# A change to a kernel

A Trainium2 kernel in raw Bass. Each change is traced through the code before it is run; then its result is given, and at the end why.

## The inputs

From the reference program:

~~~python
D_MODEL = 2048
BATCH = 1
SEQ = 256
DEPTH = 1
GRID_W = 64
CTX_LEN = 256
Q_BLOCK = 128
HEAD_DIM = 128
BRANCH_W = 512
N_BRANCHES = 4
MIX_W = N_BRANCHES * BRANCH_W
A_HEADS = 4
A_KV_HEADS = 2
B_HEADS = 4
NA_KH = 8
NA_KW = 16
C_HEADS = 4
C_KV_HEADS = 2
WINDOW = 128
D_HEADS = 4
MLA_KV_RANK = 512
MLA_NOPE = 128
MLA_ROPE = 64
MLA_V = 128
MLA_QK = MLA_NOPE + MLA_ROPE
ROPE_THETA = 10000.0
EPS = 1e-6
IN_SPLITS = (
    A_HEADS * HEAD_DIM, A_KV_HEADS * HEAD_DIM, A_KV_HEADS * HEAD_DIM, BRANCH_W,
    B_HEADS * HEAD_DIM, B_HEADS * HEAD_DIM, B_HEADS * HEAD_DIM, BRANCH_W,
    C_HEADS * HEAD_DIM, C_KV_HEADS * HEAD_DIM, C_KV_HEADS * HEAD_DIM, BRANCH_W,
    D_HEADS * MLA_QK, MLA_KV_RANK, MLA_ROPE, BRANCH_W,
)
IN_COLS = sum(IN_SPLITS)
PLE_DIM = 256
SSM_HEAD_DIM = 64
SSM_INNER = D_MODEL
SSM_HEADS = SSM_INNER // SSM_HEAD_DIM
SSM_GROUPS = 4
SSM_STATE = 128
SSM_CONV = 4
SSM_CHUNK = 128
SSM_HPG = SSM_HEADS // SSM_GROUPS
ATT_HEAD_DIM = 64
FFN_CONV = 3
def setup_inputs(seed=0):
    out = dict(first_inputs(seed))
    for name, value in second_inputs(seed + 1).items():
        if name != "x":
            out[name + "_2"] = value
    return out
def setup_inputs(seed=0):
    import zlib
    import numpy as np
    out = dict(_drawn_inputs(seed))
    spreads = {}
    factors = {'ctx': 3.539,
     'norm_g': 8.0,
     'b_ada': 8.0,
     'a_q_g': 8.0,
     'a_k_g': 8.0,
     'b_q_g': 8.0,
     'b_k_g': 8.0,
     'b_rpb': 8.0,
     'c_q_g': 8.0,
     'c_k_g': 8.0,
     'c_sink': 8.0,
     'd_q_g': 8.0,
     'd_k_g': 8.0,
     'd_kv_g': 8.0,
     'd_w_uk': 6.962,
     'attn_norm_g_2': 3.142,
     'conv_b_2': 28.072,
     'd_skip_2': 200.0,
     'ssm_norm_g_2': 37.776,
     'q_norm_g_2': 67.683,
     'k_norm_g_2': 8.0,
     'sinks_2': 200.0,
     'ffn_norm_g_2': 13.317,
     'ffn_conv_b_2': 13.267,
     'ple_norm_g_2': 200.0,
     'ple_post_g_2': 200.0}
    for name, (base, spread) in spreads.items():
        noise = np.random.default_rng([zlib.crc32(name.encode()), seed]).standard_normal(out[name].shape)
        drawn = base * np.exp(spread * noise) if base else spread * noise
        out[name] = __import__('jax').numpy.asarray(drawn.astype(out[name].dtype))
    for name, factor in factors.items():
        out[name] = (out[name] * factor).astype(out[name].dtype)
    return out
~~~

## The kernel

This version passes the check below. Parts that the changes do not touch are left out, as marked.

~~~python
from contextlib import ExitStack
import numpy as np
import concourse.bass as bass
from concourse import mybir
F32 = mybir.dt.float32
FR = mybir.dt.float32r
I32 = mybir.dt.int32
ALU = mybir.AluOpType
ACT = mybir.ActivationFunctionType
AX = mybir.AxisListType.X
P = 128
D = 2048
NT = 2
# ... lines 14 to 24 left out
JOBS1 = [(512, 512, 4, 0), (0, 512, 2, None), (1024, 512, 2, None),
# ... lines 26 to 28 left out
PCW = 2624
JOBS2 = ([(5152, 512, "T"), (5120, 32, "N")] + [(c, 512, "T") for c in range(5664, 8224, 512)]
         + [(c, 512, "F") for c in range(2048, 5120, 512)] + [(c, 512, "T") for c in range(0, 2048, 512)])
# ... lines 32 to 34 left out
def shape_constants():
# ... lines 36 to 46 left out
    for off, n in ((K_ROPEH, 64), (K_ROPER, 32)):
        f = n // 2
        inv = (np.float32(10000.0) ** (-np.arange(f, dtype=np.float32) / np.float32(f))).astype(np.float32)
        for t in range(NT):
# ... lines 51 to 53 left out
            c[:, off + 2 * n * t:off + 2 * n * t + n] = np.cos(ang)
            c[:, off + 2 * n * t + n:off + 2 * n * (t + 1)] = np.sin(ang)
# ... lines 56 to 77 left out
def build(nc, a, out):
    ctx = ExitStack()
    with ctx:
# ... lines 81 to 89 left out
        XH, XL = XHL[:, 0, :], XHL[:, 1, :]
        TMP = at("tmp", 51032, [P, 2, 512])
# ... lines 92 to 107 left out
        PX = at("px", 35840, [P, NT, IN1])
        PC = at("pc", 20480, [P, NT, PCW])
        RPB = [PX[0:64, h // 2, 2560 + 896 * (h % 2):3456 + 896 * (h % 2)].rearrange("p (r c) -> p r c", r=7)
               for h in range(4)]
        SQ = at("sq1", 49792, [P, 1024])
        RT = at("rope_tmp", 25728, [P, 4, 384])
# ... lines 114 to 124 left out
        RTAB = at("rope_tab", 51800, [P, 256])
# ... lines 126 to 134 left out
        Z = at("z", 12288, [P, NT, D])
# ... lines 136 to 173 left out
        PXH, PXL = at("p_hi", 49152, [P, 512], FR), at("p_lo", 49664, [P, 512], FR)
# ... lines 175 to 177 left out
        bank = [ctx.enter_context(nc.psum_tensor(f"bank{i}", [P, 512], F32)) for i in range(8)]
# ... lines 179 to 200 left out
        evac = sem("evac")
# ... lines 202 to 209 left out
        sc_done = sem("scores_done")
# ... lines 211 to 219 left out
        ht_copied = sem("heads_t_copied")
# ... lines 221 to 261 left out
        N_IN1, J_IN1 = 0, 8
        N_KV, J_KV = N_IN1 + 15 * 8, J_IN1 + 15
        N_O1, J_O1 = N_KV + 4, J_KV + 2
# ... lines 265 to 273 left out
        def banks_of(j):
            return bank[0:4] if j % 2 == 0 else bank[4:8]
# ... lines 276 to 283 left out
        def kv_banks(j):
            return banks_of(j + 1)
# ... lines 286 to 305 left out
        def tiles_of(phase):
            if phase == "in1":
                return [[(a["w_in"], 256 * g, 2, c, w) for g in range(8)] for c, w, _, _ in JOBS1]
            if phase == "kv":
                return [[(a[x], 256 * g, 2, 0, 512) for g in range(2)] for x in ("d_w_uk", "d_w_uv")]
            if phase == "o1":
                return [[(a["w_out"], 256 * g, 2, c, 512) for g in range(8)] for c in range(0, D, 512)]
            if phase == "in2":
                return [[(a["w_in_2"], 0, 16, c, w)] if w == 32 else
                        [(a["w_in_2"], 256 * g, 2, c, w) for g in range(8)] for c, w, _ in JOBS2]
            if phase == "o2":
                return [[(a["w_out_2"], 256 * g, 2, c, 512) for g in range(16)] for c in range(0, D, 512)]
            if phase == "dn":
                return [[(a["w_down_2"], 256 * g, 2, c, 512) for g in range(22)] for c in range(0, D, 512)]
            if phase == "pp":
                return [[(a["w_ple_proj_2"], 0, 2, c, 512)] for c in range(0, D, 512)]
            if phase == "pg":
# ... lines 323 to 327 left out
        for n, (jj, g) in enumerate(IN1_ORDER):
            TILES.append(floats(IN1_T[jj][g]))
            if g == 7:
                LAST[n] = J_IN1 + jj
        for first, jobs in ((N_KV, KV_T), (N_O1, O1_T),
# ... lines 333 to 335 left out
            for job in jobs:
                TILES.extend(floats(t) for t in job)
                LAST[len(TILES) - 1] = J_IN1 + len(LAST)
        assert N_END == len(TILES)
        QKV_JOBS = {1: "A", 4: "B", 8: "C"}
        GATE_JOBS = {2: "A", 6: "B", 9: "C"}
# ... lines 342 to 346 left out
        KVH = {"A": 2, "B": 4, "C": 2, "D": 4}
        COL = {"A": A0, "B": B0, "C": C0, "D": D0}
        PCC = {"A": 0, "B": 512, "C": 1536, "D": 2048}
        OCOL = {"A": 0, "B": 512, "C": 1024, "D": 1536}
        GCOL = {"A": 1024, "B": 3072, "C": 4608, "D": DG}
        SSQ = {"A": 48, "B": 96, "C": 136, "D": 72}
# ... lines 353 to 356 left out
        def kd(tt):
            return PX[:, tt % 2, 768 * (tt // 2):768 * (tt // 2) + 768].rearrange("p (h d) -> p h d", h=4)
        def vd(tt):
            return PX[:, tt, CKV:CKV + 512] if tt < 2 else PC[:, tt - 2, 2048:2560]
        def value1(m, h, blk):
# ... lines 362 to 364 left out
            if blk < 2:
                return PC[:, blk, PCC[m] + KVH[m] * P + j * P:PCC[m] + KVH[m] * P + (j + 1) * P]
            c = COL[m] + 512 + KVH[m] * P + j * P
            return PX[:, blk - 2, c:c + P]
        def key_rows(m, j, blk, lo, n):
            if m == "D":
                return kd((blk + 2) % 4)[:, j, lo:lo + n]
            if blk < 2:
                return PC[:, blk, PCC[m] + j * P + lo:PCC[m] + j * P + lo + n]
            c = COL[m] + 512 + j * P + lo
            return PX[:, blk - 2, c:c + n]
        def query_rows(m, h, t, lo, n):
            hd = 192 if m == "D" else P
            c = COL[m] + h * hd + lo
            return PX[:, t, c:c + n]
        QTS = {"A": QT, "B": QT, "C": QTR, "D": QTD}
# ... lines 381 to 385 left out
        def key_group(m, j, lo, n, dst):
            return [key_rows(m, j, blk, lo, n) for blk in range(4)], dst
# ... lines 388 to 430 left out
        ROUNDS = {
# ... lines 432 to 434 left out
            R_KV: [([PX[:, t, CKV + k * P:CKV + (k + 1) * P] for t in range(NT)]
                    + [PC[:, t, 2048 + k * P:2048 + (k + 1) * P] for t in range(NT)],
# ... lines 437 to 445 left out
        def _(sp):
            def load(n, dst, src, slot, first=False):
                if not first:
                    sp.wait_ge(lo_ready, n - (RING - 1))
                sp.dma_start(dst, src).then_inc(w_in[slot], 16)
# ... lines 451 to 474 left out
            for n in range(6, N_KV):
# ... lines 476 to 479 left out
            for first, jobs in ((N_KV, KV_T), (N_O1, O1_T), (N_IN2, IN2_T), (N_O2, O2_T), (N_PP, PP_T)):
# ... lines 481 to 502 left out
        def _(g):
# ... lines 504 to 509 left out
            def roots(col, n, size, ready=None):
# ... lines 511 to 516 left out
                own(nc.gpsimd.tensor_scalar(s, s, 1.0 / size, EPS, ALU.mult, ALU.add))
# ... lines 518 to 521 left out
            def roots_h():
# ... lines 523 to 525 left out
                own(nc.gpsimd.tensor_tensor(v[:, :, 0:2], v[:, :, 0:2], v[:, :, 2:4], ALU.add))
                s = ST[:, 40:42]
                own(nc.gpsimd.tensor_tensor(s.rearrange("p (t j) -> p t j", j=1), v[:, :, 0:1], v[:, :, 1:2], ALU.add))
                own(nc.gpsimd.tensor_scalar(s, s, 1.0 / D, EPS, ALU.mult, ALU.add))
# ... lines 530 to 539 left out
            own(nc.gpsimd.tensor_scalar(ST[:, 32:34], ST[:, 32:34], 1.0 / D, EPS, ALU.mult, ALU.add))
# ... lines 541 to 547 left out
            g.dma_start(RTAB[:, :], a["const"][:, K_ROPEH:K_ROPEH + 256]).then_inc(s_tabh, 16)
            own(nc.gpsimd.memset(PX[0:64, :, 2560:4352], 0.0))
# ... lines 550 to 552 left out
            g.dma_start(rpb_dram.rearrange("p (t c) -> p t c", t=NT), PX[0:64, :, 2560:4352]).then_inc(s_rpb, 16)
            roots(SSQ["A"], 16, P)
            roots(SSQ["B"], 24, P)
# ... lines 556 to 565 left out
            own(nc.gpsimd.tensor_scalar(dq, dq, 1.0 / 192, EPS, ALU.mult, ALU.add))
            nc.gpsimd.tensor_tensor(dq, dq, half[:, 0:8], ALU.pow).then_inc(s_dqr, 1)
            roots(36, 4, 512)
            g.wait_ge(tile_used, N_KV)
# ... lines 570 to 613 left out
        def _(act):
# ... lines 615 to 623 left out
            def copy(dst, src):
                return nc.scalar.activation(dst, src, ACT.Copy)
            def phase(first, end, copy_out, later=None, moving=None, begin=None):
                for n in range(begin or first + 2, end + 2):
                    if moving is not None and n - 2 - first < len(ROUNDS[moving]):
                        one_round(moving, n - 2 - first)
                    split(n)
                    if n - 2 in LAST:
                        act.wait_ge(tile_used, n - 1)
                        copy_out(LAST[n - 2])
                    for back in range(3, 14):
                        if later and n - back in LAST and n - back >= first:
                            later(LAST[n - back], back)
# ... lines 637 to 639 left out
            def one_round(first, k):
                r, (_, pieces, place) = first + k, ROUNDS[first][k]
                act.wait_ge(tr, r + 1)
                if pieces[0][3] is not None and r % 2 == 1:
                    if r >= 2:
                        act.wait_ge(xl_ready, r - 1)
                    for c0, c1, scale, shift in pieces:
                        ins = nc.scalar.activation(TMP[:, 1, c0:c1], round_bank(r)[:, c0:c1], ACT.Identity, scale=scale,
                                                   bias=shift)
                    own(ins)
                    copy(XH[:, place:place + 512], TMP[:, 1, :]).then_inc(xh_ready, 1)
                    return
                for c0, c1, scale, shift in pieces:
                    dst, src = (PXH if first == R_PP else XH)[:, place + c0:place + c1], round_bank(r)[:, c0:c1]
                    if scale is None:
                        ins = copy(dst, src)
                    elif shift is None:
                        ins = nc.scalar.activation(dst, src, ACT.Copy, scale=scale)
                    else:
                        ins = nc.scalar.activation(dst, src, ACT.Identity, scale=scale, bias=shift)
# ... lines 660 to 669 stand in the diff
                        if t == 0 or k < 3:
                            own(ins)
                    if k == 3:
                        ins.then_inc(sums, 1)
                return f
            def groups(first, todo, b0=6):
                for k, (src, dst) in enumerate(todo, first):
                    act.wait_ge(ht, k + 1)
                    n = dst.shape[0]
                    b = bank[b0 + k % 2][0:n, :]
                    if len(dst.shape) == 3:
                        b = b.rearrange("p (a c) -> p a c", a=dst.shape[1])
                    copy(dst, b).then_inc(ht_copied, 1)
            def prob(u, s_of, width, nh, sink, buf):
                act.wait_ge(nm_ready, u + 1)
                if u >= 2:
                    act.wait_ge(pt_done, u - 1)
                for i in range(nh):
                    ins = nc.scalar.activation(buf[:, u % 2, i * width:(i + 1) * width],
                                               score_bank(u)[:, i * width:(i + 1) * width], ACT.Exp,
# ... lines 690 to 739 left out
            split(8)
            def out_in1(j):
                c, w, nt, pc = JOBS1[j - J_IN1]
                if j == J_IN1:
                    act.wait_ge(s_modc, 4)
                if j == J_IN1 + 5:
                    act.wait_ge(s_rpb, 16)
                if j == J_IN1 + 10:
                    act.wait_ge(s_gcols, 1)
                for tt in range(nt):
                    dst = PX[:, tt, c:c + w] if tt < NT else PC[:, tt - NT, pc:pc + w]
                    ins = copy(dst, banks_of(j)[tt][:, 0:w])
                ins.then_inc(evac, 1)
            def gate_exp(m, k):
                act.wait_ge(sums, k)
                nc.scalar.activation(SQ[:, :].rearrange("p (t n) -> p t n", t=NT),
                                     PX[:, :, GCOL[m]:GCOL[m] + 512], ACT.Tanh, scale=0.5).then_inc(se_exp, 1)
            def later_in1(j, back):
                m = GATE_JOBS.get(j - J_IN1)
# ... lines 759 to 765 stand in the diff
            def attend1(first, end, begun=False):
                if not begun:
                    prob1(first)
                for u in range(first, end):
                    if u + 1 < end:
                        prob1(u + 1)
                    copy_pt(u, PT)
                    if 2 <= u <= 5:
                        one_round(R_KV, u - 2)
                    if u == 6:
                        gate_exp("D", 5)
                    for k in GROUPS_AT.get(u, ()):
                        groups(k, GROUPS1[k:k + 1])
            groups(0, GROUPS1[0:4])
            attend1(0, 8)
            def out_kv(j):
                if j == J_KV:
                    act.wait_ge(o_done, 8)
                    for tt in range(4):
                        ins = copy(kd(tt)[:, :, 0:P], kv_banks(j)[tt][:, :].rearrange("p (h d) -> p h d", h=4))
                else:
                    for tt in range(2, 4):
                        ins = copy(vd(tt), kv_banks(j)[tt][:, :])
                ins.then_inc(evac, 1)
            def later_kv(j, back):
                if j == J_KV and back == 3:
                    groups(4, GROUPS1[4:10], 2)
            phase(N_KV, N_O1 - 1, out_kv, later_kv)
# ... lines 794 to 796 left out
            out_kv(J_KV + 1)
# ... lines 798 to 807 left out
            phase(N_O1, N_IN2, gate_rows, later_o1, R_O1)
            job_squares(J_O1, JUNK)(J_O1 + 3, 3)
            def out_in2(j):
                c, w, kind = JOBS2[j - J_IN2]
                b = banks_of(j)
                if j == J_IN2:
                    act.wait_ge(rstd, 7)
                if kind == "N":
                    copy(DTF[0:32, :], b[0][0:32, 0:256]).then_inc(dt_rows, 1)
                    return
                if kind == "F":
# ... lines 819 to 822 left out
                for t in range(NT):
                    if c < 2048:
                        dst = Z[:, t, c:c + w]
                    elif c < 7200:
                        dst = Q2[:, t, c - 5152:c - 5152 + w]
                    else:
                        dst = KV2[:, t, c - 7200:c - 7200 + w]
                    ins = nc.scalar.activation(dst, b[t][:, 0:w], ACT.Copy, scale=ST[:, 40 + t:41 + t])
                ins.then_inc(evac, 1)
            def later_in2(j, back):
                c, w, kind = JOBS2[j - J_IN2]
                if w == 32 and back == 3:
                    act.wait_ge(dt_t, 1)
                    for t in range(NT):
                        ins = nc.scalar.activation(DTR[:, t, :], banks_of(j)[1][:, 32 * t:32 * t + 32], ACT.Copy,
# ... lines 838 to 843 left out
                    act.wait_ge(s_dt_v, 1)
                    own(nc.scalar.activation(DT_E, DT_T, ACT.Exp))
                    nc.scalar.activation(DT_EA, S2[:, 32:64], ACT.Exp)
                    nc.scalar.activation(DT_L, DT_E, ACT.Ln, bias=1.0).then_inc(s_dt_a, 1)
                if w == 32 and back == 6:
                    act.wait_ge(s_ang, 1)
                    nc.scalar.activation(SIN, ANG, ACT.Sin)
                    nc.scalar.activation(COS, ANG2, ACT.Sin).then_inc(s_sin, 1)
                if c < 2048 and back == 3:
                    act.wait_ge(evac, j + 1)
                    if c:
                        act.wait_ge(z_done, c // W)
                    nc.scalar.activation(ZE[:, :, :], Z[:, :, c:c + W], ACT.Tanh, scale=0.5).then_inc(se_exp, 1)
                if kind == "F" and back == 5:
                    q = (c - 2048) // W
                    act.wait_ge(xb_ready, q + 1)
                    if q >= 2:
                        act.wait_ge(cv_used, q - 1)
                    for i in range(4):
                        k = 4 * q + i
# ... lines 864 to 870 stand in the diff
            for n in range(N_IN2 + 2, N_IN2 + 5):
                split(n)
            one_round(R_IN2, 6)
            one_round(R_IN2, 7)
            def decay(b):
                act.wait_ge(seg_ps, b + 1)
                if b >= 3:
                    act.wait_ge(y_mm, b - 2)
                nc.scalar.activation(m_ring(b), bank[b % 4][:, :].rearrange("p (h l) -> p h l", h=4),
                                     ACT.Exp).then_inc(seg_e, 1)
            def states_step(i):
                if i == 5:
                    act.wait_ge(s_dt_v, 3)
                    nc.scalar.activation(DEC, DL, ACT.Exp)
                    nc.scalar.activation(E1, CS[:, 32:64], ACT.Exp).then_inc(s_dt_a, 1)
                if i == 6:
                    act.wait_ge(s_hs, 16)
                if 6 <= i < 15:
                    groups(HT_XS + i - 6, XS_GROUPS[i - 6:i - 5])
                if i in (22, 23):
# ... lines 891 to 896 left out
            phase(N_IN2, NZ, out_in2, later_in2, begin=N_IN2 + 5)
            for n in range(NZ + 2, N_O2 + 2):
                phase(N_IN2, n - 1, out_in2, later_in2, begin=n)
# ... lines 900 to 966 left out
            phase(N_O2, N_PP, lambda j: None, later_o2, R_O2)
# ... lines 968 to 978 left out
            GB, UB = banks_of(J_UP), banks_of(J_UP + 1)
# ... lines 980 to 1021 left out
            phase(N_DN + 2, N_PG, lambda j: None, later_dn, begin=N_DN + 9)
# ... lines 1023 to 1036 left out
            def out_pg(j):
                if j > J_PG:
                    act.wait_ge(evac, j)
                for t in range(NT):
                    ins = nc.scalar.activation(SG[:, t, :], banks_of(j)[t][:, :], ACT.Tanh, scale=ST[:, 42 + t:43 + t])
                ins.then_inc(se_exp, 1)
            phase(N_PG, N_END, out_pg, begin=N_PG + 7)
        @block.vector
        def _(dve):
            own = Chain(dve, v_own)
            tt_, ts_, stt = nc.vector.tensor_tensor, nc.vector.tensor_scalar, nc.vector.scalar_tensor_tensor
            def lo(n, slot, size):
                dve.wait_ge(hi_ready, n + 1)
                tt_(wlo[:, slot, 0:size], raw[:, slot, 0:size], whi[:, slot, 0:size].bitcast(F32),
                    ALU.subtract).then_inc(lo_ready, 1)
# ... lines 1052 to 1054 left out
            def phase(first, end, copy_out=None, later=None, moving=None, begin=None):
                for n in range(begin or first + 2, end + 2):
                    if moving is not None and (moving in (R_O1, R_O2)) <= n - 2 - first < len(ROUNDS[moving]):
                        one_round(moving, n - 2 - first)
                    split(n)
                    for gate_no in GATE_AT.get(n - 1, ()):
                        gate_tile(gate_no)
                    if n == N_IN1 + 77:
                        gate_columns()
                    if copy_out and n - 2 in LAST:
                        dve.wait_ge(tile_used, n - 1)
                        copy_out(LAST[n - 2])
                    for back in range(3, 14):
                        if later and n - back in LAST and n - back >= first:
                            later(LAST[n - back], back)
# ... lines 1070 to 1072 left out
            def one_round(first, k):
                r, (_, pieces, place) = first + k, ROUNDS[first][k]
                dve.wait_ge(xh_ready, r + 1)
                if pieces[0][3] is not None and r % 2 == 0:
                    if r >= 2:
                        dve.wait_ge(xl_ready, r - 1)
                    for c0, c1, scale, shift in pieces:
                        ins = ts_(TMP[:, r % 2, c0:c1], round_bank(r)[:, c0:c1], scale, shift, ALU.mult, ALU.add)
                    own(ins)
                if pieces[0][3] is not None:
                    tt_(XL[:, place:place + 512], TMP[:, r % 2, :], XH[:, place:place + 512].bitcast(F32),
                        ALU.subtract).then_inc(xl_ready, 1)
                    return
                xh, xl = (PXH, PXL) if first == R_PP else (XH, XL)
                for c0, c1, scale, _ in pieces:
                    lo_, hi_ = xl[:, place + c0:place + c1], xh[:, place + c0:place + c1].bitcast(F32)
                    src = round_bank(r)[:, c0:c1]
                    if scale is None:
                        ins = tt_(lo_, src, hi_, ALU.subtract)
                    else:
                        ins = stt(lo_, src, scale, hi_, ALU.mult, ALU.subtract)
                ins.then_inc(xl_ready, 1)
            def silu_from_tanh(t, x):
                own(stt(t, t, 1.0, x, ALU.add, ALU.mult))
                return ts_(x, t, 0.5, None, ALU.mult)
            def heads3(ap, nh):
                return ap.rearrange("p (h d) -> p h d", h=nh)
            def per_head(col, nh, hd):
                return ST[:, col:col + nh].rearrange("p (h d) -> p h d", d=1).to_broadcast([P, nh, hd])
            def over_heads(ap, nh):
                return ap.rearrange("p (h d) -> p h d", h=1).to_broadcast([P, nh, ap.shape[1]])
            def squares(src, col, scratch):
                nh, hd = src.shape[1], src.shape[2]
                q = heads3(scratch[:, 0:nh * hd], nh)
                own(tt_(q, src, src, ALU.mult))
                own(nc.vector.tensor_reduce(ST[:, col:col + nh], q, AX, ALU.add))
            def scale_heads(src, col, gains):
                h = 0
                for n, gain in gains:
                    for k in range(h, h + n):
# ... lines 1113 to 1129 stand in the diff
            nc.vector.tensor_copy(CT.rearrange("p (k w) -> p w k", w=2),
                                  bank[4][:, 0:32].rearrange("p (w k) -> p w k", w=2))
            dve.wait_ge(s_ones, 1)
            nc.vector.tensor_copy(CT32[:, :, 0:2].rearrange("p k w -> p w k"),
                                  bank[4][:, 0:32].rearrange("p (w k) -> p w k", w=2)).then_inc(s_ctc, 1)
            dve.wait_ge(s_xrs, 1)
            for t in range(NT):
                ts_(H0N[:, t, :], H0N[:, t, :], ST[:, 32 + t:33 + t], None, ALU.mult)
            dve.wait_ge(rstd, 1)
            for t in range(NT):
                ins = ts_(CX[:, t, :], CX[:, t, :], ST[:, 34 + t:35 + t], None, ALU.mult)
            ins.then_inc(xn_ready, 1)
            dve.wait_ge(s_colp, 1)
            nc.vector.tensor_copy(COLS[:, 0:124], bank[5][:, 0:124])
            ts_(COLS[:, 128:224], bank[5][:, 128:224], 0.5, None, ALU.mult)
            own(nc.vector.tensor_copy(COLS[:, 224:256], bank[5][:, 224:256]))
            own(ts_(COLS[:, 80:104], COLS[:, 80:104], 0.5, None, ALU.mult))
            dve.sem_inc(s_cols, 1)
            def mod_columns(i):
                dve.wait_ge(s_modc, i + 1)
# ... lines 1150 to 1153 left out
                own(tt_(sb, b[:, 0], pair(MCOL_B[:, 16 + 4 * i:20 + 4 * i]), ALU.add))
                tt_(bb, b[:, 1], pair(MCOL_B[:, 4 * i:4 * i + 4]), ALU.add)
                own(stt(sb, sb, 1.0, pair(COLS[:, 4 * i:4 * i + 4]), ALU.add, ALU.mult))
# ... lines 1157 to 1172 left out
            def gate_tile(g):
                c, k = g // 8, 2 * (g % 8)
                dve.wait_ge(gw_in[g % 2], 16 * (g // 2 + 1))
                for i in range(2):
# ... lines 1177 to 1179 left out
                    else:
                        ins = stt(GACC[c][:, :], w, s, GACC[c][:, :], ALU.mult, ALU.add)
                    own(ins)
                dve.sem_inc(gw_used, 1)
            def gate_columns():
                dve.wait_ge(s_gc, 1)
                own(tt_(GCOLS, bank[7][:, 0:32].rearrange("p (k w) -> p k w", w=2)[:, :, 0], GCOL_B, ALU.add))
                dve.sem_inc(s_gcols, 1)
            gains = {"A": (G1B[:, 0:128], G1B[:, 128:256]), "B": (G1B[:, 256:384], G1B[:, 384:512]),
                     "C": (G1B[:, 512:640], G1B[:, 640:768]), "D": (G1D[:, 0:192], G1D[:, 192:384])}
            def qk_parts(m):
                nk = KVH[m]
                if m == "D":
                    return ([(heads3(PX[:, t, D0:D0 + 768], 4), 4, SSQ[m] + 4 * t, t) for t in range(NT)]
                            + [(kd(tt), 0, SSQ[m] + 8 + 4 * tt, tt if tt < NT else None) for tt in range(4)])
                return ([(heads3(PX[:, t, COL[m]:COL[m] + 512 + nk * P], 4 + nk), 4, SSQ[m] + (4 + nk) * t, t)
                         for t in range(NT)]
                        + [(heads3(PC[:, t, PCC[m]:PCC[m] + nk * P], nk), 0, SSQ[m] + (4 + nk) * NT + nk * t, None)
                           for t in range(NT)])
            def head_squares(m, i):
                src, _, col, _ = qk_parts(m)[i]
                squares(src, col, SQ)
            def head_scale(m, i):
# ... lines 1203 to 1214 stand in the diff
            def negmax(u, nh, width, scale, masked, nsink):
                dve.wait_ge(sc_done, u + 1)
                if masked is not None:
                    cols, mask = masked
                    own(tt_(cols, cols, mask, ALU.add))
                own(nc.vector.tensor_reduce(MX[:, u % 4, 0:nh],
                                            score_bank(u)[:, :].rearrange("p (h k) -> p h k", h=nh), AX, ALU.max))
                if nsink is None:
                    ts_(NM[:, u % 4, 0:nh], MX[:, u % 4, 0:nh], -scale, None, ALU.mult).then_inc(nm_ready, 1)
                    return
                own(stt(NM[:, u % 4, 0:nh], MX[:, u % 4, 0:nh], -scale, nsink, ALU.mult, ALU.min))
                tt_(MX[:, u % 4, 0:nh], NM[:, u % 4, 0:nh], nsink, ALU.subtract).then_inc(nm_ready, 1)
            def denominator(u, nh, sink):
                dve.wait_ge(ex_done, u + 1)
                if sink:
                    own(tt_(SM[:, u % 4, 0:nh], SM[:, u % 4, 0:nh], ES[:, u % 4, 0:nh], ALU.add))
                own(nc.vector.reciprocal(RS[:, u % 4, 0:nh], SM[:, u % 4, 0:nh]))
                dve.wait_ge(pv_done, u + 1)
            def scores1(u):
                m, h, t = UNITS1[u]
                s = bank[u % 2]
                masked = None
                if m == "B":
# ... lines 1238 to 1242 left out
            def output1(u):
                m, h, t = UNITS1[u]
                denominator(u, 1, m == "C")
                stt(O1[:, t, OCOL[m] + h * P:OCOL[m] + (h + 1) * P], output_bank(u)[:, 0:P], RS[:, u % 4, 0:1],
                    PX[:, t, GCOL[m] + h * P:GCOL[m] + (h + 1) * P], ALU.mult, ALU.mult).then_inc(o_done, 1)
            def key_scale(h, tts):
                for tt in tts:
                    k = kd(tt)[:, h, :]
                    col = SSQ["D"] + 8 + 4 * tt + h
                    ins = stt(k, k, ST[:, col:col + 1], gains["D"][1], ALU.mult, ALU.mult)
                own(ins)
            def key_rope(pair, t):
                rope(kd(t)[:, 2 * pair:2 * pair + 2, P:192], RTABD[:, 64 * t:32 + 64 * t],
                     RTABD[:, 32 + 64 * t:64 + 64 * t], RT)
# ... lines 1257 to 1279 left out
                        dve.sem_inc(kd_ready, 1)
                if end == 32:
                    one_round(R_O1, 0)
                output1(end - 1)
            LATENT = [PX[:, tt, CKV:CKV + 512] if tt < 2 else PC[:, tt - 2, 2048:2560] for tt in range(4)]
            def later_in1(j, back):
                jj = j - J_IN1
                if jj in QKV_JOBS:
                    m = QKV_JOBS[jj]
                    if back == 3:
                        if m == "A":
                            dve.wait_ge(s_tabh, 7 * 16)
                        dve.wait_ge(evac, j + 1)
                    if back in (3, 4):
                        head_squares(m, back - 3)
                    if back == 5:
                        head_squares(m, 2)
                        head_squares(m, 3)
                        dve.sem_inc(sums, 1)
                    if back == 8:
# ... lines 1300 to 1307 stand in the diff
                        dve.sem_inc(hd_ready, 1)
                if jj == 11:
                    if back == 3:
                        dve.wait_ge(evac, j + 1)
                    if back in (5, 6):
                        head_squares("D", back - 5)
                    if back == 6:
                        dve.sem_inc(s_dq, 1)
                    if back == 9:
                        dve.wait_ge(s_dqr, 1)
                        dve.wait_ge(s_tab, 6 * 16)
                    if back in (9, 11):
                        head_scale("D", (back - 9) // 2)
                    if back in (10, 12):
                        head_rope("D", (back - 10) // 2)
                    if back == 12:
                        dve.sem_inc(hd_ready, 1)
                if jj in GATE_JOBS and back == 5:
                    gate(GATE_JOBS[jj], 2 + MIX.index(GATE_JOBS[jj]))
                if jj == 13:
                    if back == 3:
                        dve.wait_ge(evac, j + 1)
                    if back in (3, 4, 5, 6):
                        squares(heads3(LATENT[back - 3], 1), 36 + back - 3, SQ)
                    if back == 6:
                        dve.sem_inc(sums, 1)
                    if back == 9:
                        dve.wait_ge(rstd, 5)
# ... lines 1336 to 1342 stand in the diff
                src = PX[:, tt, DROPE:DROPE + 64] if tt < 2 else PC[:, tt - 2, 2560:2624]
                ins = nc.vector.tensor_copy(kd(tt)[:, :, P:192], over_heads(src, 4))
            own(ins)
            dve.wait_ge(s_bm, 16 * 16)
            for t in range(NT):
                v = BM[:, t].rearrange("p h r c -> p (h r) c")
                ins = stt(v, v, 1.0 / S128, over_heads(BMK[:, :], 16), ALU.mult, ALU.add)
            own(ins)
            own(ts_(SNK1[:, 4:8], SNK1[:, 0:4], -1.0, None, ALU.mult))
            def later_kv(j, back):
                if j == J_KV and back == 3:
                    dve.wait_ge(evac, J_KV + 1)
                    for tt in range(4):
                        head_squares("D", 2 + tt)
                    dve.sem_inc(sums, 1)
            def out_kv(j):
                if j == J_KV + 1:
                    for tt in range(2):
                        ins = nc.vector.tensor_copy(vd(tt), kv_banks(j)[tt][:, :])
                    ins.then_inc(s_uv, 1)
            phase(N_KV, N_O1 - 1, out_kv, later_kv)
# ... lines 1364 to 1367 left out
            out_kv(J_KV + 1)
            attend1(8, 32, True)
            def out_o1(j):
# ... lines 1371 to 1375 left out
                for t in range(NT):
                    ins = tt_(TMP[:, t, :], banks_of(j)[t][:, :], GATE[:, c:c + W], ALU.mult)
                own(ins)
                ins = tt_(H[:, :, c:c + W], H[:, :, c:c + W], TMP[:, :, :], ALU.add)
# ... lines 1380 to 1383 left out
            phase(N_O1, N_IN2, out_o1, later_o1, R_O1)
            def normalize(src, col, parts, dst):
                for k in parts:
                    c = k * W
                    for t in range(NT):
                        ins = ts_(dst[:, t, c:c + W], src[:, t, c:c + W], ST[:, col + t:col + t + 1], None, ALU.mult)
                    ins.then_inc(xn_ready, 1)
            def dt_part(back):
                if back == 3:
                    dve.wait_ge(s_t5, 9 * 16)
                    dve.wait_ge(evac, J_IN2 + 2)
                    own(tt_(DT_V, DTR, S2[:, 0:32].rearrange("p (a h) -> p a h", a=1).to_broadcast([P, NT, 32]),
                            ALU.add))
# ... lines 1397 to 1402 left out
                if back == 4:
# ... lines 1404 to 1406 left out
                    for part in (6.28125, 0.0019350051879882812, 3.019915981956753e-07):
                        own(stt(ANG, ANG_K, -part, ANG, ALU.mult, ALU.add))
                if back == 5:
# ... lines 1410 to 1412 left out
                    ts_(ANG2, ANG2, float(np.pi / 2), None, ALU.add).then_inc(s_ang, 1)
                if back == 7:
                    dve.wait_ge(s_dt_a, 1)
                    own(stt(DT, DT_V, 0.0, DT_L, ALU.max, ALU.add))
# ... lines 1417 to 1420 left out
            def qk_part(k, j, back):
# ... lines 1422 to 1428 left out
                if back == 4:
                    nc.vector.tensor_reduce(ST[:, QK2 + 16 * k:QK2 + 16 * k + 16], heads3(SQ2[:, :], 16), AX,
                                            ALU.add).then_inc(sums, 1)
# ... lines 1432 to 1440 left out
                if back == 8:
                    if k == 0:
                        dve.wait_ge(s_sin, 1)
                    for t in range(NT):
                        rope(heads[t][:, :, 0:16], COS_[:, t, :], SIN_[:, t, :], RT2)
                    if k == 4:
                        dve.sem_inc(qk_ready, 1)
            def later_in2(j, back):
                c, w, kind = JOBS2[j - J_IN2]
# ... lines 1450 to 1457 left out
                if kind != "F":
                    return
                q = (c - 2048) // W
                if back == 3:
                    dve.wait_ge(low_copied, q + 1)
                    for i in range(4):
                        x = xbc(4 * q + i)[:, 0, :]
                        ins = tt_(x, banks_of(j)[i][:, 0:256], x, ALU.add)
# ... lines 1466 to 1473 left out
                if back in (6, 7, 8):
# ... lines 1475 to 1477 left out
                    for i in range(4):
# ... lines 1479 to 1481 left out
                        ins = stt(y[:, tap:256], x[:, 0:256 - tap], wt, y[:, tap:256], ALU.mult, ALU.add)
# ... lines 1483 to 1486 left out
                if back == 11:
                    dve.wait_ge(cve_ready, q + 1)
                    own(stt(xbc(4 * q, 4), CVE[:, q % 2], 1.0, CV[:, q % 2], ALU.add, ALU.mult))
# ... lines 1490 to 1508 left out
            def states_step(i):
                if i == 3:
                    dve.wait_ge(s_cs, 1)
                    own(nc.vector.tensor_copy(CS, bank[2][:, 0:96]))
                    tt_(DL, CS[:, 64:96], CS[:, 0:32], ALU.subtract).then_inc(s_dt_v, 1)
# ... lines 1514 to 1535 left out
                if i in (25, 26, 28, 29):
# ... lines 1537 to 1542 left out
                    own(tt_(Y[:, 1, k * W:(k + 1) * W], Y[:, 1, k * W:(k + 1) * W], YO[:, :], ALU.add))
# ... lines 1544 to 1546 left out
            phase(N_IN2, NZ, None, later_in2, begin=N_IN2 + 5)
            for n in range(NZ + 2, N_O2 + 2):
                phase(N_IN2, n - 1, None, later_in2, begin=n)
                states_step(n - NZ)
            def add_y(k):
# ... lines 1552 to 1554 left out
                own(tt_(yv, bank[6 + k % 2][:, :], yv, ALU.add))
# ... lines 1556 to 1596 left out
            def add_h(first):
                def f(j):
                    c = (j - first) * W
                    for t in range(NT):
                        h = H[:, t, c:c + W]
                        ins = tt_(h, banks_of(j)[t][:, :], h, ALU.add)
# ... lines 1603 to 1608 left out
            phase(N_O2, N_PP, add_h(J_O2), later_o2, R_O2)
# ... lines 1610 to 1620 left out
            def whole(b4, count):
                dve.wait_ge(low_copied, count)
                for f in range(4):
                    ins = tt_(UX[:, f, :], b4[f][:, 0:256], UX[:, f, :], ALU.add)
                own(ins)
                dve.sem_inc(evac, 1)
            def conv3(acc, chunk, part):
                def tap(k, i):
                    x, y = UX[:, i, :], acc[:, i, :]
                    wt = FC[:, bass.ds(chunk + ((2 - k) * 88 + i), 1)]
                    if k == 0:
                        return ts_(y, x, wt, FC[:, bass.ds(chunk + (264 + i), 1)], ALU.mult, ALU.add)
                    return stt(y[:, k:256], x[:, 0:256 - k], wt, y[:, k:256], ALU.mult, ALU.add)
# ... lines 1634 to 1642 left out
            def after_up(pair, part):
# ... lines 1644 to 1647 left out
                if part == 4:
                    dve.wait_ge(e_ready, pair + 1)
                    own(stt(EG[:, :, :], EG[:, :, :], 1.0, AG[:, :, :], ALU.add, ALU.mult))
                if part == 5:
                    stt(EG[:, :, :], EG[:, :, :], 0.5, AU[:, :, :], ALU.mult, ALU.mult).then_inc(ff_ready, 1)
            def low_product(pair, place):
                dve.wait_ge(ff_hi, pair + 1)
                sl = bass.ds(place, 1024) if not isinstance(place, int) else slice(place, place + 1024)
                tt_(XL[:, sl].rearrange("p (c t) -> p c t", c=4), EG[:, :, :],
                    XH[:, sl].bitcast(F32).rearrange("p (c t) -> p c t", c=4), ALU.subtract).then_inc(ff_lo, 1)
# ... lines 1658 to 1665 left out
            GB, UB = banks_of(J_UP), banks_of(J_UP + 1)
# ... lines 1667 to 1696 left out
            phase(N_DN + 2, N_PG, add_h(J_DN), later_dn, begin=N_DN + 9)
# ... lines 1698 to 1701 left out
            def out_pg(j):
# ... lines 1703 to 1711 left out
                own(stt(SG[:, :, :], SG[:, :, :], 1.0, PE_[:, :, c:c + W], ALU.add, ALU.mult))
                stt(H[:, :, c:c + W], SG[:, :, :], 0.5, H[:, :, c:c + W], ALU.mult, ALU.add).then_inc(evac, 1)
            phase(N_PG, N_END, out_pg, begin=N_PG + 5)
        @block.tensor
        def _(pe):
# ... lines 1717 to 1720 left out
            def token_major(b4, nt, t, k0, last, stride, base, width, slot, xh=XH, xl=XL, c0=0):
                for c in range(c0, t):
# ... lines 1723 to 1725 left out
                    for tt in range(nt):
                        o = base + k * stride + tt * P
                        for i, (x, w) in enumerate(((xl, wh), (xh, wh), (xh, wl))):
                            ins = mm(b4[tt][:, 0:width], x[:, o:o + P], w, start=k == 0 and i == 0,
# ... lines 1730 to 1762 left out
            def jobs(first, j0, tiles, stride, base=0, kinds=None, nts=None, moving=None, normalized=None):
                n = first
                for jj, job in enumerate(tiles):
# ... lines 1766 to 1770 left out
                    for t in job:
# ... lines 1772 to 1796 left out
                        if kinds and kinds[jj] == "N":
                            tile(n, n % RING, lambda: narrow(banks_of(j)[0], n % RING, base))
                        elif kinds and kinds[jj] == "F":
                            tile(n, n % RING, lambda: feature_major(banks_of(j), t[2], k0, last, n % RING, base))
                        else:
                            tile(n, n % RING, lambda: token_major(banks_of(j), nts[jj] if nts else NT, t[2], k0, last,
# ... lines 1803 to 1824 left out
                        if n == N_IN2 + 8:
                            pe.wait_ge(rstd, 7)
                            for tt in range(NT):
                                ins = mm(bank[2][:, tt * P:(tt + 1) * P], ST[:, 40 + tt:41 + tt].to_broadcast([P, P]),
                                         ID[:, :], start=True, stop=True)
                            ins.then_inc(rb_ps, 1)
                        if n == N_IN2 + 10:
                            pe.wait_ge(dt_rows, 1)
                            for tt in range(NT):
                                ins = nc.tensor.transpose(banks_of(J_IN2 + 1)[1][:, 32 * tt:32 * tt + 32],
                                                          DTF[0:32, tt * P:(tt + 1) * P], ID[0:32, 0:32])
# ... lines 1836 to 1882 left out
            def in1_tile(n):
                jj, g = IN1_ORDER[n]
                pe.wait_ge(xl_ready, R_X + 2 * g + 2)
                tile(n, n % RING, lambda: token_major(banks_of(J_IN1 + jj), JOBS1[jj][2], 2, 2 * g, KD - 1, 512, 0, 512,
# ... lines 1887 to 1920 left out
            pe.wait_ge(evac, J_IN1)
# ... lines 1922 to 1924 left out
            jobs(16, J_IN1 + 2, IN1_T[2:], 512, 0, nts=[j[2] for j in JOBS1[2:]])
# ... lines 1926 to 1947 left out
            def attend1(first, end, begun=False):
# ... lines 1949 to 1956 left out
                    if u + 2 < end:
                        scores1(u + 2)
                    if u == 9:
                        pe.wait_ge(s_uv, 1)
                        pe.wait_ge(evac, J_O1)
                    if u > first:
                        values1(u - 1)
                    if 4 <= u <= 5:
                        one_round(R_KV, u - 2)
                    if u == 31:
                        for k in range(3):
                            one_round(R_O1, k)
                    for k in GROUPS_AT.get(u, ()):
                        if k == 10:
                            pe.wait_ge(hd_ready, 3)
                        if k == 14:
                            pe.wait_ge(hd_ready, 4)
                        if k in (16, 22):
                            pe.wait_ge(kd_ready, k // 11)
                        groups(k, GROUPS1[k:k + 1])
# ... lines 1977 to 1982 stand in the diff
                j, g = J_KV + (n - N_KV) // 2, (n - N_KV) % 2
                if n == N_KV + 2:
                    pe.wait_ge(o_done, 8)
                if n == N_KV + 3:
                    pe.wait_ge(hd_ready, 2)
                    pe.wait_ge(evac, J_KV + 1)
                    groups(4, GROUPS1[4:10], 2)
                if n < N_KV + 3:
                    tile(n, n % RING, lambda: token_major(kv_banks(j), 4, 2, 2 * g, 3, 512, 0, 512, n % RING))
                    continue
                pe.wait_ge(lo_ready, n + 1)
                token_major(kv_banks(j), 4, 1, 2 * g, 3, 512, 0, 512, n % RING)
                scores1(8)
                scores1(9)
                token_major(kv_banks(j), 4, 2, 2 * g, 3, 512, 0, 512, n % RING, c0=1).then_inc(tile_used, 1)
            attend1(8, 32, True)
            pe.wait_ge(o_done, 31)
            jobs(N_O1, J_O1, O1_T, 256, moving=R_O1)
            TRI, SLT, ONE = KC2[:, 256:384], KC2[:, 384:512], KC2[:, 512:640]
            def seg(b):
# ... lines 2003 to 2145 left out
            def up_job(j, n, counted):
                pe.wait_ge(evac, counted(j - 1, 2))
                for g in range(8):
# ... lines 2149 to 2155 left out
                    tile(counted(n + g, 16), (n + g) % RING,
                         lambda: feature_major(banks_of(j), 2, 2 * g, KD - 1, (n + g) % RING))
# ... lines 2158 to 2165 left out
def kernel(**inputs):
# ... lines 2167 to 2174 left out
    for name, value in {**inputs, "const": shape_constants()}.items():
# ... lines 2176 to 2182 left out
        aps[name] = nc.dram_tensor(f"in_{name}", v.shape, mybir.dt.from_np(v.dtype), kind="ExternalInput").ap()
    out = nc.dram_tensor("out", (1, NT * P, D), F32, kind="ExternalOutput").ap()
# ... lines 2185 to 2187 left out
~~~

## The check

Each version is built for the chip and then run in the instruction-level simulator with its race detector on. The run must end, and the outputs must be finite and agree with the reference within bounds. A version can fail by a data race, a semaphore race, a deadlock, NaN or inf, wrong values, a read of memory that it has not written, or a refusal by the build. The simulator fills memory that was never written with NaN and refuses most reads of bytes that still belong to an earlier tile. The race detector takes semaphore waits and drains, with what follows from them, as order. Queue order serves between TensorE's matmuls and transposes, except in the row-tile case below; on another engine it does not order a compute instruction's write after an earlier compute instruction's read, whatever the distance. It also counts as data races, when nothing orders them, two engines on one PSUM bank and 32-partition quadrant, reads included; two matmuls from different row tiles of one tiling mode into one bank and quadrant; and two Pool instructions in which different Q7 cores both read or both write the same 16 partitions, the cores being counted from each operand's start partition. A wait on an engine's compute instruction covers its earlier compute instructions. Most reads of SBUF or PSUM bytes last written under another tensor's name are refused, padding included.

## Change 1, to the kernel above

~~~diff
--- before.py
+++ after.py
@@ -660,10 +660,10 @@
                 ins.then_inc(xh_ready, 1)
             def job_squares(first, junk):
                 def f(j, back):
-                    if back != 3:
+                    k = j - first
+                    if back != (4 if k < 3 else 3):
                         return
                     act.wait_ge(evac, j + 1)
-                    k = j - first
                     for t in range(NT):
                         ins = nc.scalar.activation(junk[:, 0:W], H[:, t, k * W:(k + 1) * W], ACT.Square,
                                                    accum_out=ST[:, 112 + 4 * t + k:113 + 4 * t + k])
@@ -759,7 +759,7 @@
                 if m and back == 3:
                     act.wait_ge(evac, j + 1)
                     gate_exp(m, 2 + MIX.index(m))
-            phase(N_IN1, N_KV, out_in1, later_in1, begin=9)
+            phase(N_IN1, N_KV, lambda j: j < J_KV - 1 and out_in1(j), later_in1, begin=9)
             def prob1(u):
                 m, _, _ = UNITS1[u]
                 prob(u, S192 if m == "D" else S128, 512, 1, m == "C", PR)
@@ -864,7 +864,7 @@
                         ins = nc.scalar.activation(CV[:, q % 2, i:i + 1, :], xbc(k), ACT.Identity,
                                                    scale=COLS[:, 200 + k:201 + k], bias=COLS[:, 80 + k:81 + k])
                     ins.then_inc(tap0, 1)
-                if kind == "F" and back == 10:
+                if kind == "F" and back == 9:
                     q = (c - 2048) // W
                     act.wait_ge(cv_ready, q + 1)
                     nc.scalar.activation(CVE[:, q % 2], CV[:, q % 2], ACT.Tanh).then_inc(cve_ready, 1)
@@ -1113,17 +1113,19 @@
                         ins = stt(src[:, k, :], src[:, k, :], ST[:, col + k:col + k + 1], gain, ALU.mult, ALU.mult)
                     h += n
                 own(ins)
-            def rope(src, cos, sin, tmp):
+            def rope(src, cos, sin, tmp, halves=(0, 1)):
                 nh, n = src.shape[1], src.shape[2] // 2
                 x1, x2 = src[:, :, 0:n], src[:, :, n:2 * n]
                 c, s = over_heads(cos, nh), over_heads(sin, nh)
                 v = [heads3(tmp[:, k, 0:nh * n], nh) for k in range(4)]
-                tt_(v[0], x1, c, ALU.mult)
-                tt_(v[1], x2, s, ALU.mult)
-                tt_(v[2], x1, s, ALU.mult)
-                own(tt_(v[3], x2, c, ALU.mult))
-                tt_(x1, v[0], v[1], ALU.subtract)
-                own(tt_(x2, v[2], v[3], ALU.add))
+                if 0 in halves:
+                    tt_(v[0], x1, c, ALU.mult)
+                    tt_(v[1], x2, s, ALU.mult)
+                    tt_(v[2], x1, s, ALU.mult)
+                    own(tt_(v[3], x2, c, ALU.mult))
+                if 1 in halves:
+                    tt_(x1, v[0], v[1], ALU.subtract)
+                    own(tt_(x2, v[2], v[3], ALU.add))
             dve.wait_ge(se_exp, 1)
             silu_from_tanh(CE[0:32, :], CROW[0:32, :]).then_inc(s_silc, 1)
             dve.wait_ge(s_ct, 1)
@@ -1203,12 +1205,12 @@
                 src, nq, col, _ = qk_parts(m)[i]
                 nk = src.shape[1] - nq
                 scale_heads(src, col, ([(nq, gains[m][0])] if nq else []) + ([(nk, gains[m][1])] if nk else []))
-            def head_rope(m, i):
+            def head_rope(m, i, halves=(0, 1)):
                 src, _, _, t = qk_parts(m)[i]
                 if m == "D":
                     rope(src[:, :, P:192], RTABD[:, 64 * t:32 + 64 * t], RTABD[:, 32 + 64 * t:64 + 64 * t], RT)
                 else:
-                    rope(src, RTAB[:, 128 * t:128 * t + 64], RTAB[:, 128 * t + 64:128 * t + 128], RT)
+                    rope(src, RTAB[:, 128 * t:128 * t + 64], RTAB[:, 128 * t + 64:128 * t + 128], RT, halves)
             def gate(m, k):
                 dve.wait_ge(se_exp, k)
                 own(silu_from_tanh(SQ[:, :].rearrange("p (t n) -> p t n", t=NT), PX[:, :, GCOL[m]:GCOL[m] + 512]))
@@ -1300,8 +1302,8 @@
                         dve.wait_ge(rstd, 2 + MIX.index(m))
                     if back in (8, 10):
                         head_scale(m, (back - 8) // 2)
-                    if back in (9, 11) and m != "B":
-                        head_rope(m, (back - 9) // 2)
+                    if 9 <= back <= 12 and m != "B":
+                        head_rope(m, (back - 9) // 2, ((back - 9) % 2,))
                     if back == 12:
                         head_scale(m, 2)
                         head_scale(m, 3)
@@ -1336,7 +1338,15 @@
                         for tt in range(4):
                             ins = ts_(LATENT[tt], LATENT[tt], ST[:, 36 + tt:37 + tt], None, ALU.mult)
                         ins.then_inc(xn_ready, 1)
-            phase(N_IN1, N_KV, None, later_in1, begin=9)
+            def out_in1(j):
+                if j == J_KV - 1:
+                    c, w, nt, pc = JOBS1[j - J_IN1]
+                    dve.wait_ge(evac, j)
+                    for tt in range(nt):
+                        dst = PX[:, tt, c:c + w] if tt < NT else PC[:, tt - NT, pc:pc + w]
+                        ins = nc.vector.tensor_copy(dst, banks_of(j)[tt][:, 0:w])
+                    ins.then_inc(evac, 1)
+            phase(N_IN1, N_KV, out_in1, later_in1, begin=9)
             attend1(0, 8)
             dve.wait_ge(o_done, 8)
             for tt in range(4):
@@ -1977,6 +1987,7 @@
                 values1(end - 1)
             pe.wait_ge(hd_ready, 1)
             groups(0, GROUPS1[0:4])
+            pe.wait_ge(evac, J_KV)
             attend1(0, 8)
             pe.wait_ge(xl_ready, R_O1)
             for n in range(N_KV, N_O1):
~~~

### Trace

1. The diff, in order.
 - `job_squares` (ACT): chunks k<3 fire at back 4, k=3 stays at 3. It touches H, junk, ST columns 112 and up, `sums`.
 - ACT `phase(N_IN1, ...)`: the copy-out skips j = J_KV-1.
 - ACT CVE tanh moves from back 10 to back 9 (`cv_ready`, `cve_ready`).
 - `rope` and `head_rope` gain `halves`; `later_in1` spreads the two ropes over backs 9 to 12, with RT live between.
 - DVE gains `out_in1` for j = J_KV-1: it waits and increments `evac`, reads `banks_of(22)`, writes PX.
 - PE gains `pe.wait_ge(evac, J_KV)` before `attend1(0, 8)`.

2. Squares. O1 has 8 tiles a job. Chunk 0 ends at N_O1+7, so back 4 is n = N_O1+11; chunk 2 ends at N_IN2-9, so back 4 is N_IN2-5, inside the phase, which runs to N_IN2+1. Chunk 3 ends at N_IN2-1; its back 3 lies past the phase and is served by the printed call `job_squares(J_O1, JUNK)(J_O1 + 3, 3)`, which still matches 3. The `evac` wait is a monotone threshold j+1, and H chunk k is not rewritten by the adds of later chunks. `k == 3` still issues last, so `sums` covers all four. `later_o1`, `later_o2` and `later_dn` are left out; with 16 or 22 tiles a job, back 4 also exists there. Whether one of those wrappers filters on back is not printed.

3. Who copies job 14? J_IN1 = 8, J_KV = 23, so the job is j = 22, in bank[0:4]. LAST maps tile N_KV-1 to it. The ACT lambda runs `out_in1` only for j < 22. DVE reaches n = N_KV+1, n-2 = N_KV-1, waits `tile_used` >= N_KV, and copies. Exactly one engine copies each job. The DVE names c, w, nt, pc come from the same JOBS1 row, and a VectorE PSUM read with an SBUF fp32 write is legal.

4. Could the two incrementers of `evac` race? ACT's job 13 raises it to 22. DVE waits `evac` >= 22 before its copy and raises it to 23. ACT's next increment is `out_kv(J_KV)`, after `act.wait_ge(o_done, 8)`; the eighth `o_done` comes from DVE's `output1(7)`, issued after the copy, and a wait on an engine's compute instruction covers its earlier compute instructions. Thus the increments 22, 23, 24 are a chain, and no wait can be met by a different mix.

5. Could DVE overwrite PX bytes something else still holds? ACT formerly took waits on `s_modc`, `s_rpb` and `s_gcols` before writing. Those are still taken at jobs 0, 5 and 10, all before the increment to 22 that DVE awaits. The order carries over.

6. PSUM banks 0 to 3 after job 14. `scores1(u)` writes bank[u % 2]. Before, ACT's group copies followed its own evacuation of job 14, so that dependence is lost when DVE copies. The new PE wait on 23 comes ahead of `attend1`, hence ahead of scores1(0), with all of job 14's reads finished. Before it, `groups(0, ...)` uses banks 6 and 7, which job 13 (j=21) owned. ACT copies job 13 at n = N_KV-7 and its split of tile N_KV-1 follows; DVE's `lo` waits `hi_ready`, and PE's tile N_KV-1 depends on `lo_ready`. Job 13's evacuation is therefore ordered ahead of those groups. DVE on banks 0 to 3 and ACT on banks 6 and 7 do not share a bank.

7. Readers of job 14's columns in PX. JOBS1's last row is not printed; the D gate or the rope columns are candidates. For the D gate, `gate_exp("D", 5)` on ACT waits `sums` 5, which DVE raises at job 13's back 6, n = N_KV-3, before the new copy at N_KV+1. Is the Tanh read unordered? ACT reaches it at u == 6, after prob1(7), whose `nm_ready` >= 8 is raised by DVE's attention code after the phase. That wait covers the copy. For rope columns, the reader is DVE itself after `attend1(0, 8)`, whose many `own` calls and `o_done` wait complete later DVE instructions. Both candidates close.

8. Deadlock through the new waits. PE at `evac` 23 needs DVE at n = N_KV+1. DVE needs `lo(N_KV+1)`, thus ACT's split of that tile, and `tile_used` N_KV from PE, already issued. ACT performs split N_KV+1 in its phase, before waiting for `ht` in `groups`. PE's groups need `hd_ready` 1, from job 1 long before. DVE's rstd 5 wait at job 13's back 9 is at n = N_KV, fed by Pool after `sums`. No cycle.

9. Rope. Backs 9, 10, 11, 12 give (i, half) = (0,0), (0,1), (1,0), (1,1). Half 0 ends in `own`, so v[0] to v[3] have landed before half 1. At back 10 `head_scale(m, 1)` runs first, on token tile 1, while half 1 writes token tile 0: disjoint. The half 1 `own` precedes the next overwrite of RT. For job A the last tile is 15, so RT is live from n=24 to 25 and 26 to 27; no other printed rope falls there. Job C (jj 8) at backs 9 to 12 is 24 tiles from job 11's backs 10 and 12. Six heads of 64 fill 384, RT's width. PC ends at 20480 + 5248 = 25728, exactly where RT begins, so ACT's PC copies miss it. Half 1 of i=1 is before `hd_ready` at back 12. B is still excluded, and D ignores `halves` and does both at once.

10. CVE. DVE's taps run at backs 6, 7, 8; the line that raises `cv_ready` is left out. ACT at back 9 has already split tile n, so DVE can advance through its own backs up to 9 at that n without needing more from ACT: no cycle even with the later placement. CVE[q % 2] was last read by DVE for q-2, 16 tiles before; DVE's `cv_ready` q+1 comes later in its stream, after the `own` on that read. DVE still waits `cve_ready` at back 11.

11. Weighing. The riskiest new access is the DVE copy of job 14 against PE's scores in bank 0 and ACT's later Tanh. The first is closed by `pe.wait_ge(evac, J_KV)`, the second by `act.wait_ge(nm_ready, u + 1)`. What remains is unseen: the wrappers around `job_squares` and the row of JOBS1. The forecast is that the version passes.

Verdict before the run: it passes the check (chance of passing: 88 in 100).

### Result

The version passed the check. It also gave the right result on a Trainium2 chip.

## Why change 1 passed

A near version failed with a data race:

~~~text
PsumBankConflict: PSUM bank conflict (core 0): PE WRITE(bank0) and the earlier DVE READ(bank0) both use PSUM bank 0, partitions 0-31, and nothing orders them: the earlier instruction is DVE instruction #390 and engine PE is only synchronized with DVE instructions through #383.
Prior Instruction I-5148 : DVE TensorCopy wait:S[evac]>=22 out=[dt.float32@px_83_set+6464:[[13952, 128], [1, 512]]] in=[dt.float32@bank0_set:[[512, 128], [1, 512]]] 
[cut]
~~~

From that version to this one:

~~~diff
--- before.py
+++ after.py
@@ -1988,4 +1988,5 @@
             pe.wait_ge(hd_ready, 1)
             groups(0, GROUPS1[0:4])
+            pe.wait_ge(evac, J_KV)
             attend1(0, 8)
             pe.wait_ge(xl_ready, R_O1)
~~~

The moved copy is the weak place. ACT now skips `j = J_KV - 1` (22), and DVE copies it out of `banks_of(22)`, which is `bank[0:4]`. `scores1(u)` writes `bank[u % 2]`, so the first scores of `attend1(0, 8)` land in bank 0. Earlier, ACT did this copy before its own `groups` copies, and PE's dependence on those copies (the wait is left out) likely covered the banks. With DVE copying, that chain no longer covers the reads.

`pe.wait_ge(evac, J_KV)` restores the order. DVE's last copy raises `evac` from 22 to 23, and the wait on it covers DVE's earlier copies.

The near version differs by that line only. Its message names a DVE TensorCopy with `wait:S[evac]>=22` reading bank0, DVE instruction #390, while PE was synchronized only through #383. The PE instruction is cut; it is likely the first score matmul.

The deciding rule stands in the PSUM skill page and in the message: two engines on one bank and quadrant need an order, reads included. ACT's later Tanh is held by `nm_ready` 8 from `prob1(7)`.

The trace in hindsight. The forecast was right. Step 6 decided it: it saw that moving the copy to DVE drops the dependence through ACT's evacuation, and that the new wait on 23 precedes scores1(0). The near run shows exactly that hazard. Step 7 left the job's columns open. The message shows 512 columns at px+6464 in a row of 13952 / 2 = 6976, the last 512, likely the D gate; both of its candidates were closed anyway. Step 9's "last tile is 15" rests on the omitted `IN1_ORDER`, step 10 on the left-out line that raises `cv_ready`, and step 2 on unprinted wrappers; the pass shows no fault there. Step 6's old dependence also rests on an unprinted PE wait.

To carry over. When a PSUM evacuation moves to another engine, check the next TensorE write to each of those banks: an order that came through the old engine's later instructions does not cover the new reader, so a wait must reach its last copy.
